# A change to a kernel

A Trainium2 kernel in raw Bass. Each change is traced through the code before it is run; then its result is given, and at the end why.

## The inputs

From the reference program:

~~~python
D_MODEL = 1024
BATCH = 1
SEQ = 512
DEPTH = 2
N_A = DEPTH // 2
N_B = DEPTH - N_A
HEAD_DIM = 64
MEM_LEN = 256
N_MEM_HEADS = 4
MEM_WIDTH = N_MEM_HEADS * HEAD_DIM
MIX_WIDTH = D_MODEL - MEM_WIDTH
CONV_CH = MIX_WIDTH
CONV_WIDTH = 31
N_FOX_HEADS = MIX_WIDTH // HEAD_DIM
D_FF = 2816
FFN_CONV_WIDTH = 3
BLOCK_Q = 128
RMS_EPS = 1e-6
LN_EPS = 1e-5
GRID_W = 64
CHUNK = 128
Q_BLOCK = 128
D_A = D_MODEL // 2
H_A = 8
HD_A = D_A // H_A
D_B = D_MODEL // 2
H_B = D_B // HEAD_DIM
KV_HEADS = 2
Q_PER_KV = H_B // KV_HEADS
D_KV = KV_HEADS * HEAD_DIM
ROPE_AXIS_DIM = HEAD_DIM // 2
ROPE_THETA = 10000.0
EPS = 1e-6
SPLITS = (D_A, D_A, D_A, D_B, D_KV, D_KV, D_B)
D_IN = sum(SPLITS)
D_MIX = D_A + D_B
_drawn_inputs = setup_inputs
def setup_inputs(seed=0):
    out = dict(first_inputs(seed))
    for name, value in second_inputs(seed + 1).items():
        if name != "x":
            out[name + "_2"] = value
    return out
def setup_inputs(seed=0):
    import zlib
    import numpy as np
    out = dict(_drawn_inputs(seed))
    spreads = {}
    factors = {'ln_b': 2.724, 'g_mem': 6.029, 'ln_a_b_2': 3.948, 'q_norm_g_2': 8.0, 'k_norm_g_2': 8.0}
    for name, (base, spread) in spreads.items():
        noise = np.random.default_rng([zlib.crc32(name.encode()), seed]).standard_normal(out[name].shape)
        drawn = base * np.exp(spread * noise) if base else spread * noise
        out[name] = __import__('jax').numpy.asarray(drawn.astype(out[name].dtype))
    for name, factor in factors.items():
        out[name] = (out[name] * factor).astype(out[name].dtype)
    return out
~~~

## The kernel

This version passes the check below. Parts that the changes do not touch are left out, as marked.

~~~python
from contextlib import ExitStack
import concourse.bass as bass
from concourse import mybir
P = 128
T = 512
TM = 256
D = 1024
KT = D // P
HD = 64
MIX = 768
MT = MIX // P
CW = 31
# ... lines 13 to 21 left out
UNIT = KT * P
SLOTS = 4
LINE = 256
AHEAD = SLOTS - 1
# ... lines 26 to 38 left out
U_QM0 = U_MEM0 + 4
U_GLU = U_QM0 + 2
# ... lines 41 to 45 left out
QM_UNIT, Q_UNIT, F_UNIT = 0, 2, 2 + MT
K_UNIT = (9, 10, 12, 14, 16, 18)
V_UNIT = (11, 13, 15, 17, 19, 20)
B_UNITS = F_UNIT + 1 + 2 * MT
U_OUT1 = U_B + B_UNITS
U_UP1 = U_OUT1 + KT
U_DN1 = U_UP1 + UP_UNITS
U_IN2 = U_DN1 + DOWN_UNITS
# ... lines 54 to 60 stand in the diff
L2_UNITS = IN2_UNITS + KT
UNITS = U_IN2 + 2 * L2_UNITS
def accs_before(u):
    n = u
    for first in (U_DN0, U_DN1):
        inside = min(max(u - first, 0), DOWN_UNITS)
        n -= inside - inside // DOWN_PER_TILE
    return n
# ... lines 69 to 76 stand in the diff
                    ("qn0", 1), ("qn1", 1), ("kn0", 1), ("kn1", 1)):
        PARAMS[name] = at
# ... lines 79 to 84 stand in the diff
        self.sem, self.engine, self.n, self.at = sem, engine, 0, 0
    def did(self, ins):
        self.n += 1
        ins.then_inc(self.sem, 1)
        return ins
    def wait(self):
        self.engine.wait_ge(self.sem, self.at + self.n)
    def link(self, ins):
        self.did(ins)
        self.wait()
def two_blocks(nc, wstream, xT, memT, params, consts, rope, wsT, sbT, post_rows, out):
# ... lines 96 to 100 left out
    MUL, ADD, SUB = ALU.mult, ALU.add, ALU.subtract
    ctx = ExitStack()
    with ctx:
        start = (nc.sbuf_base + 31) // 32 * 32
        cursor = [start]
        def put(name, shape, dt, at=None):
# ... lines 107 to 110 left out
            where = cursor[0] if at is None else at
# ... lines 112 to 116 left out
        xs_hi = put("xs_hi", [P, KT, T], f32r)
        xs_lo = put("xs_lo", [P, KT, T], f32r)
        raw = [put(f"raw{s}", [P, UNIT], f32) for s in range(SLOTS)]
        w_hi = [put(f"w_hi{s}", [P, KT, P], f32r) for s in range(SLOTS)]
        w_lo = [put(f"w_lo{s}", [P, KT, P], f32r) for s in range(SLOTS)]
# ... lines 122 to 143 left out
        par = put("par", [P, N_PARAMS], f32)
        g_in = put("g_in", [P, KT], f32)
# ... lines 146 to 172 left out
        def col(name, k=0):
            return par[:, PARAMS[name] + k:PARAMS[name] + k + 1]
# ... lines 175 to 182 left out
        glu = take("glu", [P, MT, T + CW - 1])
# ... lines 184 to 188 left out
        mem_kv0 = take("mem_kv0", [P, 4, TM])
# ... lines 190 to 193 left out
        sqm_sum = take("sqm_sum", [P, TM])
        rstd_m = take("rstd_m", [P, TM])
        gate = [take(f"gate{i}", [P, T]) for i in range(2)]
# ... lines 197 to 228 left out
        bank = [two_banks[i // 2][:, i % 2, :] for i in range(8)]
# ... lines 230 to 234 left out
        b_mix = bank[7]
# ... lines 236 to 242 left out
        def turned_head(k):
            return bank[2 + k % HEAD_BANKS][:, 0:HEAD]
# ... lines 245 to 247 left out
        b_first = bank[2:6]
        b_second = [bank[6], bank[7], bank[0], bank[1]]
        g_post = qk[:, 0:2, :]
        def x_tokens(q, c):
            return x[:, QT * c:QT * c + QT, q * P:(q + 1) * P]
        def w_rows(w, slot, half):
            return w[slot][:].rearrange("p k c -> p (k c)")[:, half * T:(half + 1) * T]
# ... lines 255 to 260 stand in the diff
        first_summed = sem("first_summed")
        ln_rows_up = sem("ln_rows_up")
        ln_rows_down = sem("ln_rows_down")
        x_in = [sem(f"x_in{i}") for i in range(4)]
        mem_in = [sem("mem_in0"), sem("mem_in1")]
        l2_in = sem("l2_in")
        unit_in = [sem(f"unit_in{s}") for s in range(SLOTS)]
        unit_hi = sem("unit_hi")
        unit_lo = sem("unit_lo")
        unit_used = sem("unit_used")
        acc_free = sem("acc_free")
        consts_b = sem("consts_b")
        g_in_ok = sem("g_in_ok")
        split_hi = sem("split_hi")
# ... lines 275 to 280 left out
        cast_down = sem("cast_down")
# ... lines 282 to 298 left out
        vt_up = sem("vt_up")
# ... lines 300 to 331 left out
        xs_free = sem("xs_free")
# ... lines 333 to 365 left out
        (SP_A, SP_YA, SP_F0, SP_Q, SP_KV, SP_YF, SP_F1, SP_C0, SP_YC0, SP_C1, SP_C1_LAST, SP_YC1) = range(12)
        XF_A, XF_O0, XF_Q, XF_KV, XF_O1, XF_C = range(6)
        att_m0 = mem_attention("m0", qm0, mem_kv0, vm0, [pt0], lambda p: (o_down, p + 1), spaced)
# ... lines 369 to 408 left out
            count += tiles if name not in ("mem", "x", "ln") else 0
# ... lines 410 to 413 left out
        cast_no = {}
        count = 0
        for name in STATS:
            cast_no[name] = count
            count += 5 if name[:2] == "qk" else 1
        QK_ORDER = (4, 0, 1, 2, 3)
        def cast_bank(name, nth=0):
            if name[:2] == "qk":
                return bank[6 - nth % 2]
            return b_mix if name in ("ln0", "ln1") else bank[5] if name == "pre0" else bank[6]
        def x_parts(l, q, c):
            return 2 * QT * l + 2 * q + c + 1
        VT_M0, VT_M1, VT_F, VT_C0, VT_C1, VT_END = 0, 2, 4, 4 + MT, 5 + MT, 6 + MT
# ... lines 427 to 444 stand in the diff
            for u in range(groups * SLOTS, UNITS):
                sp.wait_ge(unit_lo, u - SLOTS + 1)
                sp.dma_start(raw[u % SLOTS][:], wstream[u]).then_inc(unit_in[u % SLOTS], 16)
            for q in range(QT):
                for c in range(2):
                    sp.wait_ge(x_new, x_parts(1, q, c))
                    sp.dma_start(out[:, q, c], o_sb(2 * q + c)).then_inc(out_done, 16)
            sp.wait_ge(out_done, 16 * KT)
        @block.gpsimd
        def _(pool):
            def low(s, u):
                pool.wait_ge(unit_hi, u + 1)
                nc.gpsimd.tensor_tensor(w_lo[s][:].rearrange("p k c -> p (k c)"), raw[s][:],
                                        w_hi[s][:].rearrange("p k c -> p (k c)").bitcast(f32),
                                        SUB).then_inc(unit_lo, 1)
# ... lines 460 to 470 left out
            def lows(first, end):
                n = (end - first) // SLOTS
                if n >= 2:
                    with pool.Fori(0, n) as g:
                        for j in range(SLOTS):
                            low((first + j) % SLOTS, g * SLOTS + first + j)
                    first += n * SLOTS
                for u in range(first, end):
                    low(u % SLOTS, u)
            def diagonals(t):
                if t >= 2:
                    pool.wait_ge(part_up, NQ * (t - 1))
                n, w0 = PE_TAPS[t], PARAMS["w_dw_a"] + t * CW + DVE_TAPS[t]
# ... lines 484 to 496 stand in the diff
                    for i in a_steps(j, k):
                        if i < att_m0.n:
                            scale_block(att_m0, i)
                if 6 <= j < 10:
                    diagonals(j - 4)
            lows(U_MEM1 + AHEAD, U_B + AHEAD)
            for j in range(B_UNITS):
                low((U_B + j + AHEAD) % SLOTS, U_B + j + AHEAD)
# ... lines 505 to 517 left out
        def _(act):
            A = nc.scalar.activation
            own = Tally(act_did, act)
            def high(u, g=0):
                s = u % SLOTS
                if u >= SLOTS:
                    act.wait_ge(unit_used, g * SLOTS + (u - SLOTS + 1))
                act.wait_ge(unit_in[s], g * 16 + (u // SLOTS + 1) * 16)
                A(w_hi[s][:].rearrange("p k c -> p (k c)"), raw[s][:], ACT.Copy).then_inc(unit_hi, 1)
# ... lines 527 to 530 left out
            def split(no, gain, source, ready=None):
                for k in range(KT):
# ... lines 533 to 535 left out
                    A(xs_hi[:, k, :], source(k), ACT.Copy, **kw).then_inc(split_hi, 1)
# ... lines 537 to 542 left out
            def tile_free(change, last_unit, k):
                if k < KT - 1:
                    act.wait_ge(xs_free, (KT - 1) * change + k + 1)
# ... lines 546 to 577 left out
            def odd_down(a, i):
# ... lines 579 to 583 left out
                A(pt_of(a, p)[1][:, 0:nt, qt * P:(qt + 1) * P], a.t[1][:, 0:nt * P].rearrange("p (k q) -> p k q", q=P),
                  ACT.Copy).then_inc(at_pt_odd, 1)
            def out_high(a):
                def hook(p):
                    act.wait_ge(at_o, 2 * (a.p0 + p) + 2)
                    A(xs_hi[:, a.tile0 + p, :], a.o[(a.p0 + p) % len(a.o)][:], ACT.Copy).then_inc(split_hi, 1)
                return hook
            def values_down(no, dst, src_bank):
                act.wait_ge(vt_up, no + 1)
                A(dst, src_bank, ACT.Copy).then_inc(vt_down, 1)
            def ffn(l, up, dn, name):
# ... lines 595 to 597 left out
                with act.Fori(0, FT // 2) as g:
                    for j in range(2):
# ... lines 600 to 604 left out
                        for e, (src, dst) in enumerate(((u_g, t_g), (u_v, t_v))):
                            act.wait_ge(acc_free, g * 4 + (acc0 + 2 * j + e + 1))
# ... lines 607 to 609 left out
                            A(dst[:], src[:, 2:T + 2], ACT.Identity, scale=par[:, bass.ds(ch * 3 + (w0 + 2), 1)],
                              bias=par[:, bass.ds(ch + b0, 1)]).then_inc(tap0, 1)
# ... lines 612 to 614 left out
                        A(hid_hi[:, pair, :], t_g[:], ACT.Copy).then_inc(h_hi, 1)
                for m in range(KT):
                    for c in range(DOWN_PER_TILE):
                        high_for(dn + m * DOWN_PER_TILE + c)
                    act.wait_ge(acc_free, accs_before(dn) + m + 1)
                    if l == 0:
                        square(name, m, x[:, m, :])
                        A(xs_hi[:, m, :], x[:, m, :], ACT.Copy, scale=col("g_mix1", m)).then_inc(split_hi, 1)
                    else:
# ... lines 624 to 654 stand in the diff
                            b_mix[:, 0:TM].rearrange("p (k c) -> p k c", c=P))
            def parts_down(t):
                if t:
                    act.wait_ge(fold_up, NQ * t)
                for i in range(NQ):
                    act.wait_ge(part_up, NQ * t + i + 1)
                    A(part[i][:], b_part[i][:], ACT.Copy).then_inc(part_down, 1)
            def gate_sigmoid(t):
                act.wait_ge(acc_free, U_GLU + 2 * t + 2)
# ... lines 664 to 671 stand in the diff
                    parts_down(j - 7)
                for k in range(KT):
                    for i in a_steps(j, k):
                        if i < att_m0.n:
                            exponentials(att_m0, i)
                        if 1 <= i <= att_m0.n:
                            odd_down(att_m0, i - 1)
            gate_sigmoid(MT - 1)
            high_for(U_MEM1)
            for p in range(2):
                tile_free(XF_A, U_MEM1 - 1, p)
                act.wait_ge(o_down, p + 1)
                A(xs_hi[:, p, :], qm0[:, p, :], ACT.Copy).then_inc(split_hi, 1)
# ... lines 685 to 688 left out
            A(chan_sum[:], bank[2][:], ACT.Copy).then_inc(ln_rows_down, 1)
            for t in range(MT):
                act.wait_ge(s_cent, t + 1)
                A(glu[:, t, 0:T], conv[:, t, :], ACT.Square).then_inc(ln_squared, 1)
# ... lines 693 to 695 left out
            A(rstd_ln[:], bank[4][:], ACT.Copy).then_inc(ln_rows_down, 1)
            high_for(U_OUT0)
            for t in range(MT):
                act.wait_ge(s_norm, t + 1)
                own.link(A(conv[:, t, :], conv[:, t, :], ACT.Silu, scale=col("ln_g", t), bias=col("ln_b", t)))
                if t == 0:
                    act.wait_ge(unit_used, U_MEM1)
                A(xs_hi[:, 2 + t, :], conv[:, t, :], ACT.Copy).then_inc(split_hi, 1)
            residual(U_OUT0, "f0", "g_ffn0", XF_O0)
            ffn(0, U_UP0, U_DN0, "b")
            def kv_high(k):
                tile_free(XF_Q, U_B + F_UNIT - 1, k)
                A(xs_hi[:, k, :], x[:, k, :], ACT.Copy, scale=col("g_kv", k)).then_inc(split_hi, 1)
            def y_high(k):
                tile_free(XF_KV, U_B + B_UNITS - 1, k)
                act.wait_ge(o_down, 2 + k + 1)
                src = qm1[:, k, :] if k < 2 else qf[:, k - 2, :]
                A(xs_hi[:, k, :], src, ACT.Copy).then_inc(split_hi, 1)
            def y_high_late(p):
                act.wait_ge(at_o, 2 * (att_f.p0 + p) + 2)
                tile_free(XF_KV, U_B + B_UNITS - 1, 2 + p)
                A(xs_hi[:, 2 + p, :], att_f.o[0][:], ACT.Copy).then_inc(split_hi, 1)
# ... lines 718 to 753 left out
            for l in range(2):
# ... lines 755 to 760 left out
                if l == 1:
                    squares_of_x(2)
                    for k in range(KT):
# ... lines 764 to 766 left out
                        A(xs_hi[:, k, HEAD:T], turned_last(k), ACT.Copy,
                          scale=col("pre_g1", k)).then_inc(split_hi, 1)
                    squares_of_x(3)
                a = att_g[l]
                no = (SP_YC0, SP_YC1)[l]
# ... lines 772 to 795 left out
                for j in range(3, IN2_UNITS):
# ... lines 797 to 834 left out
                    for t in range(3) if j == 3 else (j - 1,) if j <= 5 else ():
                        A(sq_qk[:, t, :], qk[:, t, :], ACT.Square).then_inc(q_sq, 1)
                        A(qk[:, t, :], qk[:, t, :], ACT.Copy,
                          scale=col(f"qn{l}" if t < 4 else f"kn{l}")).then_inc(q_gain, 1)
# ... lines 839 to 877 left out
                if l == 0:
                    for k in range(KT):
                        act.wait_ge(turned, QT - 1 + max(k - HEAD_BANKS + 1, 0))
                        A(xs_hi[:, k, 0:HEAD], turned_head(k), ACT.Copy,
                          scale=col("pre_g1", k)).then_inc(split_hi, 1)
# ... lines 883 to 885 left out
        def _(dve):
            V = nc.vector
            own = Tally(dve_did, dve)
# ... lines 889 to 891 left out
            def scaled(dst, u, width=T, by=None, factor=None, bank=None):
                src = take_acc(u, accs_before(u))
                if bank is not None:
                    src = bank
                by = rstd if by is None else by
                p = dst.shape[0]
                if factor is None:
                    V.tensor_tensor(dst, src[0:p, 0:width], by[0:p, 0:width], MUL).then_inc(acc_free, 1)
                else:
                    V.scalar_tensor_tensor(out=dst, in0=src[0:p, 0:width], scalar=factor, in1=by[0:p, 0:width],
                                           op0=MUL, op1=MUL).then_inc(acc_free, 1)
# ... lines 903 to 908 left out
            def add_square(name, k):
                base = norm_at[name][1]
                dve.wait_ge(squared, base + k + 1)
                src = (sq_va if name in ("ln0", "ln1") else sq)[(base + k) % 2][:]
# ... lines 913 to 920 left out
            def invert(name):
                n = stat_no[name]
                if name[:2] == "qk":
                    w, channels, eps = 40, HD, EPS_2
                else:
                    w = QT
                    _, _, channels, eps = NORMS[norm_at[name][0]]
                if name == "mem":
                    w = 2
                if name == "fin":
                    w = 2 * QT
                if name == "pre1":
                    dve.wait_ge(x_ss_ok, QT)
                else:
                    dve.wait_ge(stat_up, up_no[name] + 1)
                if n:
                    dve.wait_ge(cast_up, cast_no[name])
                m, t = (b_mix[:, TM + 64 * i:TM + 64 * i + w] for i in range(2))
                r = small[:, 0:w]
                sums = b_mix[:, 0:w] if name != "pre1" else x_ss[:]
                if name == "ln":
                    channels *= Q
                own.link(V.tensor_scalar(m, sums, 1.0 / channels, eps, MUL, ADD))
                if name == "fin":
                    own.link(V.tensor_scalar(r[:, 0:QT], m[:, 0:QT], EPS_2, None, MUL))
                    own.link(V.scalar_tensor_tensor(out=m[:, QT:w], in0=sums[:, QT:w], scalar=1.0 / channels,
                                                    in1=r[:, 0:QT], op0=MUL, op1=ADD))
                own.link(V.tensor_scalar(t.bitcast(i32), m.bitcast(i32), 1, None, ALU.arith_shift_right))
                own.link(V.tensor_scalar(r.bitcast(i32), t.bitcast(i32), -1.0, ROOT_BITS, MUL, ADD))
                for step in range(3):
                    own.link(V.tensor_tensor(t, m, r, MUL))
                    own.link(V.scalar_tensor_tensor(out=t, in0=t, scalar=-0.5, in1=r, op0=MUL, op1=MUL))
                    ins = V.scalar_tensor_tensor(out=r, in0=t, scalar=1.5, in1=r, op0=ADD, op1=MUL)
                    if step < 2:
                        own.link(ins)
                ins.then_inc(stat_inv, 1)
# ... lines 957 to 960 left out
            def low(no, gain, k):
                dve.wait_ge(split_hi, KT * no + k + 1)
                V.scalar_tensor_tensor(out=xs_lo[:, k, :], in0=x[:, k, :], scalar=col(gain, k),
                                       in1=xs_hi[:, k, :].bitcast(f32), op0=MUL, op1=SUB).then_inc(split_lo, 1)
            def residual(first, name, no, gain):
                for m in range(KT):
# ... lines 967 to 970 left out
                    src = take_acc(u, accs_before(u))
                    if u in (U_OUT0, U_OUT0 + 1):
                        src = bank[2 + m]
# ... lines 974 to 1022 left out
            def ffn(l, up, dn, name):
# ... lines 1024 to 1029 left out
                def pair_down(g, j, banks):
                    pair = g * 2 + j
                    n = g * 2 + (pairs0 + j)
                    for e, dst in enumerate((u_g, u_v)):
                        dve.wait_ge(unit_used, g * 4 + (up + 2 * j + e + 1))
                        V.tensor_tensor(dst[:, 2:T + 2], banks[e], rstd[:], MUL).then_inc(acc_free, 1)
# ... lines 1036 to 1049 left out
                    V.tensor_tensor(hid_lo[:, pair, :], t_g[:], hid_hi[:, pair, :].bitcast(f32),
                                    SUB).then_inc(h_lo, 1)
# ... lines 1052 to 1057 left out
                for m in range(KT):
                    dve.wait_ge(unit_used, dn + (m + 1) * DOWN_PER_TILE)
                    V.tensor_tensor(x[:, m, :], x[:, m, :], acc[(accs_before(dn) + m) % 2][:],
                                    ADD).then_inc(acc_free, 1)
# ... lines 1062 to 1064 left out
                    else:
                        add_square(name, 2 * m)
                        add_square(name, 2 * m + 1)
                        dve.wait_ge(split_hi, KT * SP_C0 + m + 1)
                        V.scalar_tensor_tensor(out=xs_lo[:, m, :], in0=x[:, m, :], scalar=g_in[:, m:m + 1],
                                               in1=xs_hi[:, m, :].bitcast(f32), op0=MUL, op1=SUB).then_inc(split_lo, 1)
            def layer_norm(name, base, src, n, total=b_vt[1], copies=1):
                dve.wait_ge(sum_up, base[0] + 1)
                for t in range(n):
                    V.scalar_tensor_tensor(out=src[:, t, :], in0=total[:], scalar=-1.0 / (n * P * copies), in1=src[:, t, :],
                                           op0=MUL, op1=ADD).then_inc(s_cent, 1)
            def partial_sum(dst, src, n):
                own.link(V.tensor_tensor(dst[:], src[:, 0, :], src[:, 1, :], ADD))
                for t in range(2, n):
                    if t < n - 1:
# ... lines 1080 to 1115 stand in the diff
                V.scalar_tensor_tensor(out=conv[:, t, :], in0=b_fold[:], scalar=col("b_dw_a", t), in1=conv[:, t, :],
                                       op0=ADD, op1=ADD).then_inc(conv_down, 1)
            def glu_product(t):
                dve.wait_ge(gate_ok, t + 1)
                V.scalar_tensor_tensor(out=glu[:, t, CW - 1:], in0=glu[:, t, CW - 1:], scalar=col("b_glu", t),
                                       in1=gate[t % 2][:], op0=ADD, op1=MUL).then_inc(glu_ok, 1)
                dve.wait_ge(glu_ok, t + 1)
            def conv_taps(t, first, end):
                even = {0: bank[7], 1: bank[7], 3: bank[2], 4: bank[2]}.get(t, chain[0])
                for tap in range(first, min(end, DVE_TAPS[t])):
# ... lines 1126 to 1129 left out
                    else:
                        dve.wait_ge(dve_did, own.n - 1)
                        own.did(V.scalar_tensor_tensor(out=c, in0=window, scalar=weight, in1=c, op0=MUL, op1=ADD))
                    if tap == DVE_TAPS[t] - 1:
                        own.wait()
                        own.link(V.tensor_tensor(conv[:, t, :], even[:], chain[1][:], ADD))
            def mem_out_down(p):
                dve.wait_ge(at_o, 2 * p + 2)
                V.tensor_copy(qm0[:, p, :], att_m0.o[0][:]).then_inc(o_down, 1)
            for j in range(2 * MT):
                t = j // 2 - 1
                if j >= 2 and j % 2 == 0:
                    own.wait()
                    glu_product(t)
                for k in range(KT):
                    at = KT * (j % 2) + k
                    for i in a_steps(j, k):
                        if i < att_m0.n:
                            maxima(att_m0, i)
                        if 1 <= i <= att_m0.n:
                            even_down(att_m0, i - 1)
                        if i < att_m0.n:
                            inverses(att_m0, i)
                        p = pair_ended(i)
                        if p is not None:
                            mem_out_down(p)
                    if t >= 0:
# ... lines 1157 to 1163 stand in the diff
            conv_finish(MT - 2)
            conv_finish(MT - 1)
            layer_norm("ln", (0,), conv, MT, bank[2], Q)
            for p in range(2):
                dve.wait_ge(split_hi, KT * SP_YA + p + 1)
                V.tensor_tensor(xs_lo[:, p, :], qm0[:, p, :], xs_hi[:, p, :].bitcast(f32), SUB).then_inc(split_lo, 1)
            for j in range(4):
                mem_down(mem_kv1, j, U_MEM1, acc[j // 2])
            invert("ln")
            spread("ln", rstd)
            for t in range(MT + 2):
                if t < MT:
                    V.tensor_tensor(conv[:, t, :], conv[:, t, :], rstd[:], MUL).then_inc(s_norm, 1)
                if t >= 2:
                    dve.wait_ge(split_hi, KT * SP_YA + t + 1)
                    V.tensor_tensor(xs_lo[:, t, :], conv[:, t - 2, :], xs_hi[:, t, :].bitcast(f32),
                                    SUB).then_inc(split_lo, 1)
# ... lines 1181 to 1186 left out
            def kv_low(k):
                dve.wait_ge(split_hi, KT * SP_KV + k + 1)
                V.scalar_tensor_tensor(out=xs_lo[:, k, :], in0=x[:, k, :], scalar=col("g_kv", k),
                                       in1=xs_hi[:, k, :].bitcast(f32), op0=MUL, op1=SUB).then_inc(split_lo, 1)
            def gate_sums():
                dve.wait_ge(f_act, 3)
                own.link(V.tensor_scalar(fl[2][:], fl[0][:], col("b_f"), 0.0, ADD, ALU.min))
# ... lines 1194 to 1197 left out
                for low in (slice(P // 4, P // 2), slice(3 * P // 4, P)):
                    V.tensor_tensor(gates[low, :], fl[3][low, :], gates[low, :].bitcast(f32), SUB).then_inc(f_done, 1)
# ... lines 1200 to 1203 left out
            def y_low(k):
                dve.wait_ge(split_hi, KT * SP_YF + k + 1)
                src = qm1[:, k, :] if k < 2 else qf[:, k - 2, :] if k < KT - 2 else att_f.o[0][:]
                V.tensor_tensor(xs_lo[:, k, :], src, xs_hi[:, k, :].bitcast(f32), SUB).then_inc(split_lo, 1)
# ... lines 1208 to 1250 left out
            def final_norm():
                dve.wait_ge(cast_up, cast_no["pre0"] + 1)
                for k in range(KT):
                    ins = V.scalar_tensor_tensor(out=x[:, k, :], in0=x[:, k, :], scalar=col("g_final", k),
                                                 in1=cast_bank("pre0")[:], op0=MUL, op1=MUL)
                ins.then_inc(cast_down, 1)
            for l in range(2):
# ... lines 1258 to 1264 left out
                no = (SP_YC0, SP_YC1)[l]
# ... lines 1266 to 1404 left out
        def _(pe):
# ... lines 1406 to 1410 left out
            def unit(u, a, hi=xs_hi, lo=xs_lo, width=T, first=None, hook=None, g=0, first_sem=None, lead=0,
                     before=(), freed=None, wait_acc=True,
                     dst=None):
                slot = u % SLOTS
                pe.wait_ge(unit_lo, g * SLOTS + (u + 1))
                if a >= 2 and wait_acc:
                    pe.wait_ge(acc_free, g * SLOTS + (a - 1))
                for k in range(KT):
                    for at, step in before:
                        if at == k:
                            step()
                    if first is not None:
                        pe.wait_ge(split_lo if first_sem is None else first_sem, first + min(k + lead, KT - 1) + 1)
                    last = products((acc[a % 2] if dst is None else dst)[:, 0:width], slot, k, hi[:, k, :], lo[:, k, :], k == 0, k == KT - 1)
                    if freed is not None and k < KT - 1:
                        last.then_inc(freed, 1)
                    if hook is not None and k in hook:
                        hook[k]()
                last.then_inc(unit_used, 1)
# ... lines 1430 to 1486 left out
            def part_unit(u, dst, first, columns, end, before=()):
# ... lines 1488 to 1494 left out
                if end:
                    last.then_inc(unit_used, 1)
            def enter_second(u, a):
# ... lines 1498 to 1500 left out
                for e in range(2):
                    pe.wait_ge(unit_lo, u + e + 1)
                    pe.wait_ge(acc_free, a - 1 + e)
# ... lines 1504 to 1507 left out
                pe.wait_ge(unit_lo, u + 3)
# ... lines 1509 to 1513 left out
            def enter_first(u, a):
                unit(u, a, first=KT * SP_C0, hook={KT - 1: lambda: stat("fin")})
                unit(u + 1, a + 1, hook={KT - 1: lambda: cast("fin", at=QT)})
                unit(u + 2, a + 2, hook={3: lambda: cast("pre0")}, wait_acc=False, dst=b_s[2])
            def stat(name, src=sq_sum, tiles=QT):
                if name in ("mem", "x"):
                    pe.wait_ge(first_summed, 1 if name == "mem" else 2)
                else:
                    _, base = norm_at[name]
                    count = NORMS[norm_at[name][0]][1]
                    pe.wait_ge(sq_added, base + count)
                n = stat_no[name]
                if n:
                    pe.wait_ge(stat_inv, n)
                for q in range(tiles):
                    last = MM(b_mix[:, q:q + 1], src[:, q * P:(q + 1) * P], ones[:, 0:1], start=True, stop=True)
                if name == "fin":
                    for q in range(tiles):
                        last = MM(b_mix[:, QT + q:QT + q + 1], sq_sum_fin[:, q * P:(q + 1) * P], ones[:, 0:1],
                                  start=True, stop=True)
                last.then_inc(stat_up, 1)
            def cast(name, tiles=QT, at=0):
                c = cast_no[name]
                pe.wait_ge(stat_inv, stat_no[name] + 1)
                if c:
                    pe.wait_ge(cast_down, c)
                for q in range(tiles):
                    last = nc.tensor.transpose(cast_bank(name)[:, q * P:(q + 1) * P],
                                               small[:, at + q:at + q + 1].to_broadcast([P, P]), ident)
                last.then_inc(cast_up, 1)
            def values_up(no, src, parts):
                if no:
                    pe.wait_ge(vt_down, no)
                b = bank[4] if no >= VT_C0 else b_mix
                for q in range(parts):
                    last = nc.tensor.transpose(b[:, q * P:(q + 1) * P], src[:, q * P:(q + 1) * P], ident)
                last.then_inc(vt_up, 1)
            def scores(a, i):
                b = a.i0 + i
                p, qt = i // QT, i % QT
                nk = keys_of(a, qt)
                if b >= len(a.s):
                    pe.wait_ge(at_exp, 2 * (b + 1 - len(a.s)))
                dst = a.s[b % len(a.s)]
# ... lines 1558 to 1578 left out
            def output(a, p):
                n = a.p0 + p
                pe.wait_ge(at_pt_even, a.i0 + QT * (p + 1))
                pe.wait_ge(at_pt_odd, a.i0 + QT * (p + 1))
                n1 = n - len(a.o)
                if n1 >= 0:
                    b = [c for c in attentions if c.p0 <= n1][-1]
                    s, v = b.read(n1 - b.p0)
                    pe.wait_ge(s, v)
                nt = a.keys // P
                for k in range(nt):
                    q0 = k * P if a.causal else 0
                    for e in range(2):
                        last = MM(a.o[n % len(a.o)][half(e), q0:T], a.v_of(2 * p + e, k), pt_of(a, p)[e][:, k, q0:T],
                                  start=(k == 0), stop=(k == nt - 1))
                        if k == nt - 1:
                            last.then_inc(at_o, 1)
# ... lines 1596 to 1605 left out
            def ffn(l, up, dn, name, no):
# ... lines 1607 to 1615 left out
                with pe.Fori(0, 2) as g:
                    for m in range(4):
                        pe.wait_ge(acc_free, g * 4 + (a0 + m - 1))
                        for c in range(DOWN_PER_TILE):
# ... lines 1620 to 1622 left out
                            pe.wait_ge(unit_lo, g * (4 * DOWN_PER_TILE) + (u + 1))
# ... lines 1624 to 1628 left out
                            last.then_inc(unit_used, 1)
# ... lines 1630 to 1650 left out
            def mem_unit(u, dst, first=None, before=()):
                pe.wait_ge(unit_lo, u + 1)
                for k in range(KT):
# ... lines 1654 to 1658 left out
                    last = products(dst, u % SLOTS, k, mem_hi[:, k, :], mem_lo[:, k, :], k == 0, k == KT - 1)
                last.then_inc(unit_used, 1)
            def half_bank(b, j):
                return b[:, j % 2 * TM:j % 2 * TM + TM]
            def a_step(i):
                if i < att_m0.n:
                    if i == 0:
                        pe.wait_ge(acc_free, U_GLU)
                    scores(att_m0, i)
                p = pair_ended(i)
                if p is not None:
                    pe.wait_ge(vt_down, VT_M0 + 2)
                    output(att_m0, p)
                if 1 <= i <= att_m0.n:
                    transposes(att_m0, i - 1)
            def ln_rows(dst, src, tiles):
                for t in tiles:
                    rows = slice(Q * (t % NQ), Q * (t % NQ) + Q)
                    last = MM(dst[rows, :], ones[:, 0:Q], src(t), start=t < NQ, stop=t + NQ >= MT)
                return last
            def ln_sums(first, end):
                pe.wait_ge(conv_down, end)
                return ln_rows(bank[2], lambda t: conv[:, t, :], range(first, end))
            def ln_total():
                pe.wait_ge(ln_rows_down, 1)
                MM(bank[2][:], ones, chan_sum[:], start=True, stop=True).then_inc(sum_up, 1)
# ... lines 1685 to 1687 left out
            def ln_stat():
                pe.wait_ge(ln_rows_down, 2)
                pe.wait_ge(stat_inv, stat_no["ln"])
                for q in range(QT):
                    last = MM(b_mix[:, q:q + 1], rstd_ln[:, q * P:(q + 1) * P], ones[:, 0:1], start=True, stop=True)
                last.then_inc(stat_up, 1)
            OUT0_BANK = (bank[2], bank[3], acc[0], acc[1])
            def out0_part(m, first, end):
                u = U_OUT0 + m
                if first == 0:
                    pe.wait_ge(unit_lo, u + 1)
                for k in range(first, end):
                    pe.wait_ge(split_lo, KT * SP_YA + k + 1)
# ... lines 1701 to 1723 stand in the diff
                    pe.wait_ge(at_pt_even, att_m0.n)
                    pe.wait_ge(at_pt_odd, att_m0.n)
                    pe.wait_ge(o_down, 2)
                if 6 <= j < 11:
                    conv_parts(j - 6)
            pe.wait_ge(acc_free, U_MEM1)
            mem_unit(U_MEM1, half_bank(acc[0], 0))
            conv_parts(MT - 1)
            ln_sums(0, MT - 1)
            mem_unit(U_MEM1 + 1, half_bank(acc[0], 1))
# ... lines 1734 to 1741 left out
            pe.wait_ge(acc_free, U_OUT0)
# ... lines 1743 to 1750 left out
            def b_step(i):
                if i < B_BLOCKS:
                    a, n = b_block(i)
                    if a is att_m1 and n == 0:
                        pe.wait_ge(acc_free, accs_before(U_B) + Q_UNIT)
# ... lines 1756 to 1758 left out
                    if a is att_f and n % QT == 0:
                        pe.wait_ge(acc_free, accs_before(U_B) + K_UNIT[n // QT] + 1)
# ... lines 1761 to 1766 left out
            def b_output(a, p):
                pe.wait_ge(vt_down, VT_M1 + 2 if a is att_m1 else VT_F + p + 1)
                output(a, p)
            def fox_values(t):
                pe.wait_ge(acc_free, accs_before(U_B) + V_UNIT[t] + 1)
                values_up(VT_F + t, vst[t % 2], QT)
            for j in range(B_UNITS):
                before = [(k, lambda i=i: b_step(i)) for k in range(KT) for i in b_steps(j, k)]
                if j - 1 in V_UNIT[:MT - 1]:
                    before.append((3, lambda: fox_values(V_UNIT.index(j - 1))))
                unit(U_B + j, accs_before(U_B) + j,
                     first=KT * SP_Q if j == 0 else KT * SP_KV if j == F_UNIT else None,
                     hook={3: lambda: stat("b")} if j == 0 else {3: lambda: cast("b")} if j == 1 else None,
                     before=before, freed=xs_free if j in (F_UNIT - 1, B_UNITS - 1) else None)
# ... lines 1781 to 1788 left out
            for l in range(2):
# ... lines 1790 to 1810 left out
                HEADS_AT = {
# ... lines 1812 to 1877 left out
                for j in range(3, IN2_UNITS):
                    before = [(k, lambda i=i: attention_step(i)) for k, i in steps_in(j)] + HEADS_AT.get(j, [])
# ... lines 1880 to 1975 left out
    put("b_f", np.tile(np.concatenate([a["b_f"], np.zeros(P // 4 - N_FOX, np.float32)]), 4))
# ... lines 1977 to 2026 left out
~~~

## The check

Each version is built for the chip and then run in the instruction-level simulator with its race detector on. The run must end, and the outputs must be finite and agree with the reference within bounds. A version can fail by a data race, a semaphore race, a deadlock, NaN or inf, wrong values, a read of memory that it has not written, or a refusal by the build. The simulator fills memory that was never written with NaN and refuses most reads of bytes that still belong to an earlier tile.

## Change 1, to the kernel above

~~~diff
--- before.py
+++ after.py
@@ -54,7 +54,7 @@
 IN2_UNITS = DFF // P
 ATT_FIRST = 9
 STEP = 6
-A_AT = [divmod(12 + 43 * i // 9, KT) for i in range(10)]
+A_AT = [divmod(16 + 39 * i // 9, KT) for i in range(10)]
 B_AT = [(3 + i, 4) for i in range(8)]
 B_AT += [divmod(11 * KT + 40 * p // 3 + q, KT) for p in range(MT) for q in (0, 3, 6, 10)]
 B_LATE = 7
@@ -69,8 +69,8 @@
 PARAMS = {}
 def _place_params():
     at = 0
-    for name, n in (("g_mix0", KT), ("g_mix1", KT), ("b_glu", 2 * MT), ("w_dw_a", MT * CW), ("b_dw_a", MT),
-                    ("ln_g", MT), ("ln_b", MT), ("g_kv", KT), ("b_f", 1), ("g_mem", KT), ("g_ffn0", KT),
+    for name, n in (("g_mem", KT), ("g_mix0", KT), ("g_mix1", KT), ("b_glu", 2 * MT), ("w_dw_a", MT * CW),
+                    ("b_dw_a", MT), ("ln_g", MT), ("ln_b", MT), ("g_kv", KT), ("b_f", 1), ("g_ffn0", KT),
                     ("g_ffn1", KT), ("w_dw_f0", 2 * FT * 3), ("w_dw_f1", 2 * FT * 3), ("b_dw_f0", 2 * FT),
                     ("b_dw_f1", 2 * FT), ("g_final", KT), ("pre_g0", KT), ("pre_g1", KT), ("post_g0", KT),
                     ("post_g1", KT), ("lna_g0", AT), ("lna_g1", AT), ("lna_b0", AT), ("lna_b1", AT),
@@ -79,6 +79,7 @@
         at += n
     return at
 N_PARAMS = _place_params()
+FIRST_PARAMS = 2 * KT
 N_CONSTS = 4 * P + 2 + N_FOX + Q
 class Tally:
     def __init__(self, sem, engine):
@@ -255,6 +256,7 @@
         def sem(name):
             return ctx.enter_context(nc.semaphore(name))
         consts_in = sem("consts_in")
+        gains_in = sem("gains_in")
         params_in = sem("params_in")
         ln_squared = sem("ln_squared")
         first_squared = sem("first_squared")
@@ -427,18 +429,30 @@
         block = ctx.enter_context(nc.Block())
         @block.sync
         def _(sp):
-            sp.dma_start(raw[0][:], wstream[0]).then_inc(unit_in[0], 16)
-            sp.dma_start(par[:], params).then_inc(params_in, 16)
+            def weights(u):
+                if u >= SLOTS:
+                    sp.wait_ge(unit_lo, u - SLOTS + 1)
+                sp.dma_start(raw[u % SLOTS][:], wstream[u]).then_inc(unit_in[u % SLOTS], 16)
+            def x_tiles(i):
+                sp.dma_start(x[:, 2 * i:2 * i + 2, :], xT[:, 2 * i:2 * i + 2, :]).then_inc(x_in[i], 16)
+            weights(0)
+            sp.dma_start(par[:, 0:FIRST_PARAMS], params[:, 0:FIRST_PARAMS]).then_inc(gains_in, 16)
             for i in range(2):
                 sp.dma_start(memx[:, 4 * i:4 * i + 4, :], memT[:, 4 * i:4 * i + 4, :]).then_inc(mem_in[i], 16)
-            sp.dma_start(raw[1][:], wstream[1]).then_inc(unit_in[1], 16)
+            weights(1)
+            weights(2)
+            x_tiles(0)
+            weights(3)
+            x_tiles(1)
+            weights(4)
+            x_tiles(2)
+            x_tiles(3)
+            sp.dma_start(par[:, FIRST_PARAMS:], params[:, FIRST_PARAMS:]).then_inc(params_in, 16)
             sp.dma_start(cst[:], consts).then_inc(consts_in, 16)
-            for i in range(4):
-                sp.dma_start(x[:, 2 * i:2 * i + 2, :], xT[:, 2 * i:2 * i + 2, :]).then_inc(x_in[i], 16)
-                if i < 2:
-                    sp.dma_start(raw[2 + i][:], wstream[2 + i]).then_inc(unit_in[2 + i], 16)
+            for u in range(SLOTS + 1, 2 * SLOTS):
+                weights(u)
             groups = UNITS // SLOTS
-            with sp.Fori(1, groups) as g:
+            with sp.Fori(2, groups) as g:
                 for s in range(SLOTS):
                     sp.wait_ge(unit_lo, g * SLOTS + s - SLOTS + 1)
                     sp.dma_start(raw[s][:], wstream[g * SLOTS + s]).then_inc(unit_in[s], 16)
@@ -484,13 +498,17 @@
                 nc.gpsimd.tensor_tensor(diag[t % 2][:, 0:n, :], fold.unsqueeze(1).to_broadcast([P, n, Q]),
                                         par[:, w0:w0 + n].unsqueeze(2).to_broadcast([P, n, Q]),
                                         MUL).then_inc(diag_ok, 1)
-            for u in range(U_GLU + AHEAD):
-                low(u % SLOTS, u)
-                if u == 4:
-                    pool.wait_ge(params_in, 16)
-                    pool.wait_ge(consts_in, 16)
-                if u in (4, 5):
-                    diagonals(u - 4)
+            low(0, 0)
+            pool.wait_ge(unit_lo, 3)
+            low(3, 3)
+            low(0, 4)
+            pool.wait_ge(unit_lo, 6)
+            low(2, 6)
+            pool.wait_ge(params_in, 16)
+            pool.wait_ge(consts_in, 16)
+            for t in range(2):
+                diagonals(t)
+                low((7 + t) % SLOTS, 7 + t)
             for j in range(2 * MT):
                 low((U_GLU + j + AHEAD) % SLOTS, U_GLU + j + AHEAD)
                 for k in range(KT):
@@ -624,31 +642,36 @@
                         square(name, 2 * m, x[:, m, :])
                         square(name, 2 * m + 1, x[:, m, :], scale=col("g_final", m))
                         A(xs_hi[:, m, :], x[:, m, :], ACT.Copy, scale=g_in[:, m:m + 1]).then_inc(split_hi, 1)
+            def x_high(k):
+                if k % 2 == 0:
+                    act.wait_ge(x_in[k // 2], 16)
+                A(xs_hi[:, k, :], x[:, k, :], ACT.Copy, scale=col("g_mix0", k)).then_inc(split_hi, 1)
             high(0)
-            act.wait_ge(params_in, 16)
+            act.wait_ge(gains_in, 16)
             for k in range(KT):
                 if k % 4 == 0:
                     act.wait_ge(mem_in[k // 4], 16)
                 A(mem_hi[:, k, :], memx[:, k, :], ACT.Copy, scale=col("g_mem", k)).then_inc(memsplit_hi, 1)
-                if k == 3:
-                    high(1)
+            high(1)
             high(2)
             for k in range(KT):
                 A(mem_sq[:, k, :], memx[:, k, :], ACT.Square).then_inc(first_squared, 1)
+                if k == 3:
+                    high(3)
             for k in range(KT):
-                if k % 2 == 0:
-                    act.wait_ge(x_in[k // 2], 16)
-                A(xs_hi[:, k, :], x[:, k, :], ACT.Copy, scale=col("g_mix0", k)).then_inc(split_hi, 1)
+                x_high(k)
+                if k == 1:
+                    high(4)
+            high(5)
+            for k in range(KT):
                 A(x_sq[:, k, :], x[:, k, :], ACT.Square).then_inc(first_squared, 1)
-                if k == 1:
-                    high(3)
-            high(4)
-            high(5)
+            high(6)
+            act.wait_ge(params_in, 16)
             act.wait_ge(consts_in, 16)
             A(ident_b[:], ident, ACT.Copy).then_inc(consts_b, 1)
             A(mask_b[:], mask, ACT.Copy).then_inc(consts_b, 1)
             A(sel[:], gate_of, ACT.Copy).then_inc(consts_b, 1)
-            for u in range(6, U_GLU + AHEAD):
+            for u in range(7, U_GLU + AHEAD):
                 high(u)
             def mem_values_down(t):
                 values_down(VT_M0 + t, vm0[:, :, t * P:(t + 1) * P],
@@ -664,8 +687,8 @@
                 A(gate[t % 2][:], gate[t % 2][:], ACT.Sigmoid, bias=col("b_glu", MT + t)).then_inc(gate_ok, 1)
             for j in range(2 * MT):
                 high_for(U_GLU + j)
-                if j < 2:
-                    mem_values_down(j)
+                if 1 <= j < 3:
+                    mem_values_down(j - 1)
                 if j >= 2 and j % 2 == 0:
                     gate_sigmoid(j // 2 - 1)
                 if 7 <= j < 12:
@@ -1080,36 +1103,45 @@
                         own.link(V.tensor_tensor(dst[:], dst[:], src[:, t, :], ADD))
                     else:
                         V.tensor_tensor(dst[:], dst[:], src[:, t, :], ADD).then_inc(s_sum, 1)
-            dve.wait_ge(params_in, 16)
-            V.tensor_tensor(g_in[:], par[:, PARAMS["g_final"]:PARAMS["g_final"] + KT],
-                            par[:, PARAMS["pre_g0"]:PARAMS["pre_g0"] + KT], MUL).then_inc(g_in_ok, 1)
+            def weight_low(u):
+                dve.wait_ge(unit_hi, u + 1)
+                dve.wait_ge(unit_lo, u)
+                V.tensor_tensor(w_lo[u % SLOTS][:].rearrange("p k c -> p (k c)"), raw[u % SLOTS][:],
+                                w_hi[u % SLOTS][:].rearrange("p k c -> p (k c)").bitcast(f32),
+                                SUB).then_inc(unit_lo, 1)
+            def mem_down(dst, j, first, src):
+                dve.wait_ge(unit_used, first + j // 2 * 2 + 2)
+                V.tensor_tensor(dst[:, j, :], src[:, j % 2 * TM:j % 2 * TM + TM], rstd_m[:], MUL).then_inc(acc_free, 1)
+            dve.wait_ge(gains_in, 16)
             for k in range(KT):
                 dve.wait_ge(memsplit_hi, k + 1)
                 V.scalar_tensor_tensor(out=mem_lo[:, k, :], in0=memx[:, k, :], scalar=col("g_mem", k),
                                        in1=mem_hi[:, k, :].bitcast(f32), op0=MUL, op1=SUB).then_inc(memsplit_lo, 1)
+            weight_low(1)
+            weight_low(2)
             dve.wait_ge(first_squared, KT)
             V.tensor_reduce(sqm_sum[:], mem_sq[:].rearrange("p k t -> p t k"), AX.X, ADD).then_inc(first_summed, 1)
             for k in range(KT):
                 dve.wait_ge(split_hi, KT * SP_A + k + 1)
                 V.scalar_tensor_tensor(out=xs_lo[:, k, :], in0=x[:, k, :], scalar=col("g_mix0", k),
                                        in1=xs_hi[:, k, :].bitcast(f32), op0=MUL, op1=SUB).then_inc(split_lo, 1)
-                if k == 5:
-                    invert("mem")
+            weight_low(5)
+            invert("mem")
             dve.wait_ge(first_squared, 2 * KT)
             V.tensor_reduce(sq_sum[:], x_sq[:].rearrange("p k t -> p t k"), AX.X, ADD).then_inc(first_summed, 1)
             spread("mem", rstd_m, TM)
-            def mem_down(dst, j, first, src):
-                dve.wait_ge(unit_used, first + j // 2 * 2 + 2)
-                V.tensor_tensor(dst[:, j, :], src[:, j % 2 * TM:j % 2 * TM + TM], rstd_m[:], MUL).then_inc(acc_free, 1)
             for j in range(4):
                 mem_down(mem_kv0, j, U_MEM0, bank[4 + j // 2])
-            dve.wait_ge(first_summed, 2)
-            for t in range(MT):
-                own.did(V.memset(glu[:, t, 0:CW - 1], 0.0))
             invert("x")
             spread("x", rstd)
             for j in range(2):
                 scaled(qm0[:, j, :], U_QM0 + j, factor=HD ** -0.5, bank=bank[2 + j])
+            dve.wait_ge(params_in, 16)
+            V.tensor_tensor(g_in[:], par[:, PARAMS["g_final"]:PARAMS["g_final"] + KT],
+                            par[:, PARAMS["pre_g0"]:PARAMS["pre_g0"] + KT], MUL).then_inc(g_in_ok, 1)
+            dve.wait_ge(first_summed, 2)
+            for t in range(MT):
+                own.did(V.memset(glu[:, t, 0:CW - 1], 0.0))
             def conv_finish(t):
                 dve.wait_ge(fold_up, NQ * (t + 1))
                 own.wait()
@@ -1157,7 +1189,8 @@
                         conv_taps(t, at, at + 1)
                 if 8 <= j < 12:
                     conv_finish(j - 8)
-                scaled(glu[:, j // 2, CW - 1:] if j % 2 == 0 else gate[j // 2 % 2][:], U_GLU + j)
+                scaled(glu[:, j // 2, CW - 1:] if j % 2 == 0 else gate[j // 2 % 2][:], U_GLU + j,
+                       bank=bank[6] if j == 2 else None)
             glu_product(MT - 1)
             own.wait()
             conv_taps(MT - 1, 0, DVE_TAPS[MT - 1])
@@ -1701,23 +1734,26 @@
                     last = products(OUT0_BANK[m][:], u % SLOTS, k, xs_hi[:, k, :], xs_lo[:, k, :], k == 0, k == KT - 1)
                 if end == KT:
                     last.then_inc(unit_used, 1)
+            def first_stat(name, *where):
+                pe.wait_ge(consts_in, 16)
+                stat(name, *where)
             for j in range(4):
                 mem_unit(U_MEM0 + j, half_bank(bank[4 + j // 2], j), first=0 if j == 0 else None)
-                if j == 2:
-                    pe.wait_ge(consts_in, 16)
-                    stat("mem", sqm_sum, 2)
-                if j == 3:
-                    cast("mem", 2)
-            unit(U_QM0, U_QM0, first=KT * SP_A, wait_acc=False, dst=bank[2])
-            unit(U_QM0 + 1, U_QM0 + 1, before=[(2, lambda: stat("x"))], wait_acc=False, dst=bank[3])
+            unit(U_QM0, U_QM0, first=KT * SP_A, before=[(1, lambda: first_stat("mem", sqm_sum, 2))], wait_acc=False,
+                 dst=bank[2])
+            unit(U_QM0 + 1, U_QM0 + 1, before=[(5, lambda: cast("mem", 2))], wait_acc=False, dst=bank[3])
             for j in range(2 * MT):
                 before = [(k, lambda i=i: a_step(i)) for k in range(KT) for i in a_steps(j, k)]
                 if j == 0:
-                    before.append((4, lambda: cast("x")))
-                unit(U_GLU + j, U_GLU + j, before=before, freed=xs_free if j == 2 * MT - 1 else None, wait_acc=j >= 2)
-                if j < 2:
-                    pe.wait_ge(acc_free, U_QM0)
-                    values_up(VT_M0 + j, mem_kv0[:, 2 + j, :], 2)
+                    before.append((7, lambda: stat("x")))
+                if j == 1:
+                    before.append((5, lambda: cast("x")))
+                if j == 2:
+                    pe.wait_ge(cast_down, cast_no["x"] + 1)
+                unit(U_GLU + j, U_GLU + j, before=before, freed=xs_free if j == 2 * MT - 1 else None, wait_acc=j >= 3,
+                     dst=bank[6] if j == 2 else None)
+                if 1 <= j < 3:
+                    values_up(VT_M0 + j - 1, mem_kv0[:, 1 + j, :], 2)
                 if 7 <= j < 12:
                     conv_fold(j - 7)
                 if j == 6:
~~~

### Trace

1. Hunks in order.
 - `A_AT` starts at 16 instead of 12.
 - `_place_params` puts `g_mem`, `g_mix0` in columns 0-15; `FIRST_PARAMS` = 16.
 - New semaphore `gains_in`.
 - SP queue: `weights(u)` with `unit_lo` waits for u >= 4, `par` loaded in two pieces, the `Fori` starts at 2.
 - Pool does lows 0, 3, 4, 6, 7, 8 and two `diagonals`.
 - ACT prologue reordered; `mem_values_down` moves from j = 0, 1 to j = 1, 2.
 - DVE gets `weight_low` for units 1, 2, 5; memsets and `g_in` move later; GLU unit 2 is read from `bank[6]`.
 - PE moves stat and cast of "mem" and "x", sends GLU unit 2 to `bank[6]`, and moves `values_up` (into `b_mix`, `bank[7]`) to after units j = 1, 2.

2. Parameters. Could a column be read before it lands? ACT and DVE read `g_mem` and `g_mix0` after `gains_in` 16. `g_in`, `diagonals` and ACT's later `b_glu` reads follow `params_in` 16. DVE also waits for `params_in` before its first `b_glu` use. The two DMAs cover 0:16 and 16: once each, so the whole of `par` is written.

3. `unit_lo` now has two incrementers. Can a wait be met by the wrong one? Pool `low(0, 0)` gives 1. DVE `weight_low(1)` waits for 1 and gives 2; `weight_low(2)` waits for 2 and gives 3. Pool waits for 3 and gives 4, 5. DVE `weight_low(5)` waits for 5 and gives 6. Pool waits for 6 and gives 7, then 8, 9 for units 7 and 8, and the loop goes on with 6 + 0 + 3 = 9. Each handover is a chain, so the count names one unit order.

4. Weight slots. `weights(4)` waits for `unit_lo` 1, after both readers of `raw[0]`; 5, 6, 7 wait for 2, 3, 4. The loop's first trip, g = 2, s = 0, waits for 8 + 0 - 3 = 5, which is unit 4's low. `w_lo` reuse is held through `unit_hi`, since `high(u)` waits for `unit_used` u - 3. The slots hold.

5. Could the prologue stall? ACT's `high(4)` needs `unit_used` 1, which needs unit 0: `unit_lo` 1 and `memsplit_lo`, neither behind `high(4)`. `high(5)` needs unit 1, `high(6)` unit 2 (`unit_lo` 3, before DVE waits on any x tile). PE's first stat in unit 4 needs `consts_in` and `first_summed` 1; DVE reduces before the x lows. `weight_low(5)` needs `unit_hi` 6 and `unit_lo` 5, both available. `invert("mem")` needs that stat, issued at k = 1 of unit 4, where only `split_lo` tiles already on their way are needed. `cast("mem")` at k = 5 of unit 5 follows. `stat("x")` in unit 6 needs `first_summed` 2, and `cast("x")` in unit 7 at k = 5 needs `stat_inv` 2. DVE's `invert("x")` stands after `mem_down`, whose banks 4 and 5 are done at `unit_used` 4. The prologue runs through.

6. Accumulator counts. Unit j = 2 writes `bank[6]` after `cast_down` shows the "x" cast copied out. Unit j = 3 has a = 9, uses `acc[1]`, and waits for `acc_free` 8 = 4 mem + 2 qm + GLU 0 and 1. Unit j = 4 waits for 9, DVE's read of `bank[6]`. Those counts agree. Which banks `att_m0.s`, `.t` and `.o` hold stands in left-out lines.

7. The removed `pe.wait_ge(acc_free, U_QM0)` before `values_up`. Who orders the read of `mem_kv0`? The `cast("x")` in unit j = 1 waits for `stat_inv` of "x", set by an operation after all four `mem_down` on DVE's FIFO queue, each of its links waited for. The reads are covered.

8. The attention steps with the new `A_AT`: i = 0 gives 16, (2, 0); i = 1 gives 16 + 39 // 9 = 20, (2, 4); i = 2 gives 24, (3, 0); i = 5 gives 37, (4, 5); i = 9 gives 55, (6, 7). Formerly they were 12, (1, 4), and 16, (2, 0), for the first two. So PE's unit j = 2 now contains both `a_step(0)` and `a_step(1)`. By `if 1 <= i <= att_m0.n`, `a_step(1)` includes `transposes(att_m0, 0)`.

9. Where does `values_up` of the second block stand against that? On PE, `if 1 <= j < 3: values_up(VT_M0 + j - 1, ...)` comes after `unit(...)`; for j = 2 it gives `vt_up` 2 only once unit 8, steps included, has been issued. On ACT for j = 2 the order is `high_for`, then `mem_values_down(1)` with `act.wait_ge(vt_up, no + 1)` = 2, then `gate_sigmoid(0)`, and only then the k loop with `exponentials(att_m0, 0)`.

10. Does `transposes(att_m0, 0)` need `exponentials(att_m0, 0)`? Its body is in left-out lines, but its output is what `odd_down` and `even_down` copy to `pt`, the probabilities used by `output`. Its input is thus what the exponentials write, from ACT. A version of it without a wait would read probabilities not yet written, so the passing code must wait there.

11. The cycle, then. PE is at (2, 4) of unit 8, waiting for exponentials of block 0. ACT is before its j = 2 k loop, waiting for `vt_up` 2. `vt_up` 2 is behind PE's wait. Can another path release it? No other instruction increments `vt_up` by then; `values_up(VT_M0, ...)` after unit j = 1 gave 1. DVE is stuck too: at j = 2 `glu_product(0)` waits for `gate_ok` 1, behind ACT's same wait, so `maxima(att_m0, 0)` has not run either.

12. Is it new? Formerly `mem_values_down(1)` stood at j = 1, fed by `values_up` after unit j = 1, whose only step was i = 0, with scores alone. The first transpose came at (2, 0), after `vt_up` 2. Shifting the steps by 4 tiles while the value transposes moved by a whole unit of 8 reversed that order. The Trainium skill page on the architecture says engines have their own instruction streams and meet only through semaphores, so a blocked stream does not pass its wait.

13. The prologue, slots and accumulator counts close. The cycle of PE and ACT in unit j = 2 depends on no timing and comes before any output, so it ranks first. The forecast is a deadlock; the remaining doubt is only in the left-out body of `transposes`.

Verdict before the run: it deadlocks (chance of passing: 7 in 100).

### Result

The version deadlocked.

~~~text
DeadlockException: Deadlock detected!
simulate(): machine quiescent with 65 timeline(s) still parked — deadlock:
  core 0 I-11909: parked on SemWait { wait: SyncWait { sync_type: semaphore, id: 120, ant_name: Some("unit_lo"), wait_mode: sem_ge_reg, wait_value: None, wait_reg: Some("SP_tmp_181") }, receive_overhead_ns: 0 }
  core 0 I-269: parked on SemWait { wait: SyncWait { sync_type: semaphore, id: 155, ant_name: Some("at_inv"), wait_mode: sem_ge_imm, wait_value: Some(1), wait_reg: None }, receive_overhead_ns: 35 }
  core 0 I-2723: parked on SemWait { wait: SyncWait { sync_type: semaphore, id: 139, ant_name: Some("gate_ok"), wait_mode: sem_ge_imm, wait_value: Some(1), wait_reg: None }, receive_overhead_ns: 7 }
[cut]
~~~

## Trying a fix

Step 11 found this cycle. `gate_ok` 1 is DVE in `glu_product(0)`; `at_inv` 1 is likely PE in `transposes(att_m0, 0)`; the `unit_lo` register wait is SP, downstream. PE must issue value block 1 before (2, 4); delaying ACT's copy instead would expose `bank[7]` to `conv_taps`.

~~~diff
--- before.py
+++ after.py
@@ -1751,8 +1751,9 @@
                 if j == 2:
                     pe.wait_ge(cast_down, cast_no["x"] + 1)
+                    before.append((3, lambda: values_up(VT_M0 + 1, mem_kv0[:, 3, :], 2)))
                 unit(U_GLU + j, U_GLU + j, before=before, freed=xs_free if j == 2 * MT - 1 else None, wait_acc=j >= 3,
                      dst=bank[6] if j == 2 else None)
-                if 1 <= j < 3:
-                    values_up(VT_M0 + j - 1, mem_kv0[:, 1 + j, :], 2)
+                if j == 1:
+                    values_up(VT_M0, mem_kv0[:, 2, :], 2)
                 if 7 <= j < 12:
                     conv_fold(j - 7)
~~~

At k = 3 PE waits only for `vt_down` 1, which ACT gives at j = 1, so `vt_up` 2 precedes the first probability transposes. ACT then copies, produces `gate_ok` 1 and reaches its exponentials, keeping `bank[7]` ordered before the taps. The new wait inside unit 8 closes no cycle. The remaining risk is `bank[6]`, now holding GLU unit 2 while attention steps run; the left-out bank assignment of `att_m0` could hide a clash there. Chance of passing: 77 in 100.

The patched version passed the check.

The run confirms that placing the second value block at k = 3 of unit j = 2 ends the deadlock; it cures the fault and shows no clash in `bank[6]`, though the patched version was not run on a chip. "`at_inv` 1 is likely PE" guessed at left-out lines: I-269 comes before DVE's I-2723, so Pool's `scale_block` fits better. PE may now wait for `vt_down` 1 inside the unit; k = 2 would also do.

## Why change 1 failed

Each engine takes its own stream in order, so a signal must not stand behind a wait that depends on it. The rule comes from the code: `vt_up` 2 is signalled only by PE's second `values_up`. Before the change that call came ahead of the first probability transposes. The printed messages show DVE parked at `gate_ok` 1, which ACT gives only after its wait for `vt_up` 2; no printed line is known to be the wait of PE or of ACT, so those two rest on the code and on the patch. A chip would hang too: the architecture page of the Trainium skill has engines with separate streams meeting only through semaphores. The chip itself was not run.

The trace in hindsight. The forecast was right. Steps 8 to 11 decided it, and the patched version bears them out by moving the second `values_up` ahead of (2, 4). Step 10 rests on the left-out body of `transposes`; it names the exponentials as the writer of its input, and step 11 has PE wait for them, while Pool's `scale_block` likely stands between. The cycle is the same either way, since DVE's `inverses` is behind `gate_ok`. Step 6 left the banks of `att_m0` open; the pass shows no clash there but does not name them.

To carry over. When a change moves a signal or a wait within one engine's stream, write out the order on every engine for the trip where they now meet, and check that no wait stands ahead of work that its own signal depends on.
